# A change to a kernel

A Trainium2 kernel in Tile. Each change is traced through the code before it is run; then its result is given, and at the end why.

## The inputs

From the reference program:

~~~python
D_MODEL = 1024
BATCH = 1
SEQ = 512
DEPTH = 1
CONV_CH = D_MODEL // 2
CONV_WIDTH = 31
N_HEADS = 8
HEAD_DIM = 64
ATTN_WIDTH = N_HEADS * HEAD_DIM
D_FF = ((8 * D_MODEL // 3 + 255) // 256) * 256
Q_BLOCK = 128
EPS = 1e-6
COL_SIZES = (2 * CONV_CH,
             ATTN_WIDTH,
             ATTN_WIDTH,
             ATTN_WIDTH,
             N_HEADS,
             D_MODEL,
             D_MODEL)
IN_COLS = sum(COL_SIZES)
COL_SPLITS = tuple(int(s) for s in np.cumsum(COL_SIZES)[:-1])
kernel_name = "hybrid_conformer_conv_fox_attention_swiglu"
_drawn_inputs = setup_inputs
def setup_inputs(seed: int = 0) -> dict:
    key = jax.random.key(seed)
    ks = jax.random.split(key, 20)
    f32 = jnp.float32
    def nrm(k, shape, fan_in):
        return jax.random.normal(k, shape, f32) * fan_in ** -0.5
    def gain(k, shape):
        return 1.0 + 0.02 * jax.random.normal(k, shape, f32)
    return {
        "x": jax.random.normal(ks[0], (BATCH, SEQ, D_MODEL), f32),
        "g_mix": gain(ks[1], (DEPTH, D_MODEL)),
        "w_in": nrm(ks[2], (DEPTH, D_MODEL, IN_COLS), D_MODEL),
        "b_forget": jax.random.uniform(ks[3], (DEPTH, N_HEADS), f32, 2.0, 5.0),
        "w_dw": nrm(ks[4], (DEPTH, CONV_WIDTH, CONV_CH), CONV_WIDTH),
        "b_dw": 0.02 * jax.random.normal(ks[5], (DEPTH, CONV_CH), f32),
        "g_conv_ln": gain(ks[6], (DEPTH, CONV_CH)),
        "b_conv_ln": 0.02 * jax.random.normal(ks[7], (DEPTH, CONV_CH), f32),
        "w_conv_out": nrm(ks[8], (DEPTH, CONV_CH, D_MODEL), CONV_CH),
        "g_q": gain(ks[9], (DEPTH, HEAD_DIM)),
        "g_k": gain(ks[10], (DEPTH, HEAD_DIM)),
        "w_attn_out": nrm(ks[11], (DEPTH, ATTN_WIDTH, D_MODEL), ATTN_WIDTH),
        "w_out": nrm(ks[12], (DEPTH, D_MODEL, D_MODEL), D_MODEL),
        "g_ffn": gain(ks[13], (DEPTH, D_MODEL)),
        "w_ffn_in": nrm(ks[14], (DEPTH, D_MODEL, 2 * D_FF), D_MODEL),
        "w_ffn_out": nrm(ks[15], (DEPTH, D_FF, D_MODEL), D_FF),
    }
def setup_inputs(seed=0):
    import zlib
    import numpy as np
    out = dict(_drawn_inputs(seed))
    spreads = {}
    factors = {'g_mix': 5.522,
     'b_dw': 10.492,
     'g_conv_ln': 20.209,
     'b_conv_ln': 48.698,
     'g_q': 8.0,
     'g_k': 8.0,
     'g_ffn': 10.351}
    for name, (base, spread) in spreads.items():
        noise = np.random.default_rng([zlib.crc32(name.encode()), seed]).standard_normal(out[name].shape)
        drawn = base * np.exp(spread * noise) if base else spread * noise
        out[name] = __import__('jax').numpy.asarray(drawn.astype(out[name].dtype))
    for name, factor in factors.items():
        out[name] = (out[name] * factor).astype(out[name].dtype)
    return out
~~~

## The kernel

This version passes the check below. Parts that the changes do not touch are left out, as marked.

~~~python
from contextlib import ExitStack, contextmanager
import concourse.bass as bass
import concourse.tile as tile
from concourse import mybir
from concourse._compat import with_exitstack
from concourse.masks import make_causal_mask, make_identity, make_upper_triangular
F32 = mybir.dt.float32
F32R = mybir.dt.float32r
BF16 = mybir.dt.bfloat16
AF = mybir.ActivationFunctionType
ALU = mybir.AluOpType
AX = mybir.AxisListType
P = 128
S = 512
NT = S // P
D = 1024
KT = D // P
CC = 512
NJ = CC // P
CW = 31
H = 8
HD = 64
AW = H * HD
DFF = 2816
NF = DFF // P
EPS = 1e-6
NEG = -1e30
A1, A2, Q0, K0, V0, GA0, GB0 = 0, 512, 1024, 1536, 2048, 2568, 3592
@with_exitstack
def hybrid_layer(ctx, tc, x, g_mix, w_in, b_forget, w_dw, b_dw, g_ln, b_ln, w_conv_out,
                 g_q, g_k, w_attn_out, w_out, g_ffn, w_ffn_in, w_ffn_out, out):
    nc = tc.nc
    A, G = nc.scalar, nc.gpsimd
    x, out = x[0], out[0]
    w_in, w_conv_out, w_attn_out = w_in[0], w_conv_out[0], w_attn_out[0]
    w_out, w_ffn_in, w_ffn_out = w_out[0], w_ffn_in[0], w_ffn_out[0]
    keep = ctx.enter_context(tc.tile_pool(name="keep", bufs=1))
    wp = ctx.enter_context(tc.tile_pool(name="wp", bufs=2))
    big = ctx.enter_context(tc.tile_pool(name="big", bufs=1))
    sm = ctx.enter_context(tc.tile_pool(name="sm", bufs=4))
    ps = ctx.enter_context(tc.tile_pool(name="ps", bufs=4, space=bass.MemoryType.PSUM))
    side = tc.alloc_tile_pool(name="side", bufs=1, side="right", reuse_waits="tile")
    ctx.enter_context(tc.manual_schedule())
    def acc(n=512):
        return ps.tile([P, n], F32, tag="acc", name="acc")
    def mx(n=512):
        return ps.tile([P, n], F32, tag="mx", name="mx")
    def slot(dt=F32, name="s2"):
        return big.tile([P, 542], dt, tag="s2", bufs=26, name=name)
    def g8(dt=F32, name="g8"):
        return side.tile([P, 4, 512], dt, tag="g8", bufs=5, name=name)
    def x4(dt=F32, name="x4"):
        return big.tile([P, D], dt, tag="x4", bufs=4, name=name)
    def wk(dt=F32, name="wk"):
        return big.tile([P, 512], dt, tag="wk", bufs=4, name=name)
    def split(hi, lo, src):
        A.copy(hi, src)
        V.tensor_tensor(lo, src, hi.bitcast(F32), op=ALU.subtract)
    class Line:
        now = 0
        threads = []
# ... lines 62 to 65 left out
        def pe_adds(cls, ns):
            cls.pe += ns
            while cls.filler and cls.ve <= cls.pe - cls.margin:
                ve = cls.ve
                if next(cls.filler, True):
                    cls.filler = None
                cls.ve += min(ve - cls.pe, 0)
        @classmethod
        def ve_adds(cls, ns):
            cls.ve = max(cls.ve, cls.pe) + ns
        @classmethod
        def spawn(cls, gen, delay=0, order=0):
            th = [cls.now + delay, gen, order]
            cls.threads.append(th)
            return th
        @classmethod
        def step(cls, th):
            try:
                th[0] = cls.now + next(th[1])
            except StopIteration:
                cls.threads.remove(th)
        @classmethod
        def tick(cls):
            cls.now += 1
            for th in sorted(cls.threads, key=lambda th: th[2]):
                while th in cls.threads and th[0] <= cls.now:
                    cls.step(th)
        @classmethod
        def join(cls, *ths):
            for th in ths:
                while th in cls.threads:
                    cls.pe = max(cls.pe, cls.ve)
                    cls.step(th)
    class Clocked:
        def __init__(self, engine, adds):
            self.engine, self.adds = engine, adds
        def __getattr__(self, name):
            f = getattr(self.engine, name)
            def call(out, *args, **kw):
                n = 1
                for d in out.shape[1:]:
                    n *= d
                self.adds(name, n, args)
                return f(out, *args, **kw)
            return call
    def v_adds(name, n, args):
        if name in ("tensor_reduce", "bn_stats"):
            n = 512
        Line.ve_adds((66 + n * (8 if name == "reciprocal" else 1)) / 0.96 + 20)
    def t_adds(name, n, args):
        if name == "transpose":
            Line.pe_adds(56 if args[0].dtype == F32R else 107)
        else:
            Line.pe_adds(max(n / 2.4, 107) if args[0].dtype == F32R else n / 0.6)
    V, T = Clocked(nc.vector, v_adds), Clocked(nc.tensor, t_adds)
    plan = []
    def add_group(w, kt, nk, c0, n, pair=None):
        first = len(plan)
        for k0 in range(0, kt, nk):
            plan.append(dict(w=w, k0=k0, nk=nk, c0=c0, n=n, pair=pair))
        return range(first, len(plan))
    ga1 = [add_group(w_in, KT, 4, A1 + j * P, P, A2 + j * P) for j in range(2)]
    ga2 = add_group(w_in, KT, 2, A1 + 256, 256, A2 + 256)
    gq = add_group(w_in, KT, 2, Q0, 512)
# ... lines 130 to 132 left out
    gg = [add_group(w_in, KT, 2, (GA0, GB0)[wh] + g * 512, 512) for wh, g in order_g]
    gya = [add_group(w_attn_out, 4, 2, g * 512, 512) for g in range(2)]
    gyc = [add_group(w_conv_out, 4, 2, g * 512, 512) for g in range(2)]
    go = [add_group(w_out, KT, 2, c * 512, 512) for c in range(2)]
    RAW = 3
    by_dma = [*range(gq[0], gg[0][0]), *range(gg[1][0], gg[-1][-1] + 1)]
    loaded, ready = [], []
    def halves(d):
        return [(0, d["c0"])] + ([(d["n"], d["pair"])] if d["pair"] is not None else [])
    def w_rows(d, c0):
        rows = d["w"][d["k0"] * P:(d["k0"] + d["nk"]) * P, :].rearrange("(k p) c -> p k c", p=P)
        return rows[:, :, c0:c0 + d["n"]]
    def load(i):
        while len(loaded) <= min(i, len(plan) - 1):
            d = plan[len(loaded)]
            n = d["n"]
            cols = n * (1 if d["pair"] is None else 2)
            raw = wp.tile([P, d["nk"], cols], F32, tag="raw", bufs=RAW, name="wraw")
            for at, c0 in halves(d):
                nc.sync.dma_start(raw[:, :, at:at + n], w_rows(d, c0))
            loaded.append(raw)
    def prepare(i):
        while len(ready) <= min(i, len(plan) - 1):
# ... lines 156 to 158 left out
            hi = wp.tile(list(raw.shape), F32R, tag="whi", bufs=3, name="whi")
            lo = wp.tile(list(raw.shape), F32R, tag="wlo", bufs=3, name="wlo")
# ... lines 161 to 169 left out
    def chunk(i):
        prepare(i + 2)
        load(i + 2 + RAW)
        d = plan[i]
        return ready[i][0], ready[i][1], d["k0"], d["nk"]
    def mm3(o, l_hi, l_lo, r_hi, r_lo, first, last):
        T.matmul(o, l_hi, r_hi, start=first, stop=False)
        T.matmul(o, l_hi, r_lo, start=False, stop=False)
        T.matmul(o, l_lo, r_hi, start=False, stop=last)
    def t_block(o, ch, col, r_of, k_end, passes=(0, 1, 2), by_k=True):
        hi, lo, k0, nk = ch
        if by_k and passes == (0, 1, 2):
            order = [(kk, p) for kk in range(nk) for p in passes]
        else:
            order = [(kk, p) for p in passes for kk in range(nk)]
        for kk, p in order:
            T.matmul(o, (hi, hi, lo)[p][:, kk, col:col + P], r_of(k0 + kk)[p == 1],
                     start=k0 + kk == 0 and p == 0, stop=k0 + kk == k_end and p == 2)
    def t_group(group, cols, r_of, done, before=None):
        bank = [acc() for _ in cols]
        k_end = plan[group[-1]]["k0"] + plan[group[-1]]["nk"] - 1
        for i in group:
            ch = chunk(i)
            if before:
                before(i)
            for s, col in enumerate(cols):
                t_block(bank[s], ch, col, r_of, k_end)
                if i == group[-1]:
                    done(s, bank)
                Line.tick()
    def n_group(group, l_of, done, tail=1, accs=acc):
        n = plan[group[0]]["n"]
        bank = [accs(n) for _ in range(NT)]
        k_end = plan[group[-1]]["k0"] + plan[group[-1]]["nk"] - 1
        def one(ch, t):
            hi, lo, k0, nk = ch
            for kk in range(nk):
                l_hi, l_lo = l_of(k0 + kk, t)
                mm3(bank[t], l_hi, l_lo, hi[:, kk, :], lo[:, kk, :], k0 + kk == 0, k0 + kk == k_end)
        body, last = group[:len(group) - tail], group[len(group) - tail:]
        for i in body:
            ch = chunk(i)
            for t in range(NT):
                one(ch, t)
                Line.tick()
        prepare(last[0] + 2)
        load(last[0] + 2 + RAW)
        chs = [ready[i] + (plan[i]["k0"], plan[i]["nk"]) for i in last]
        todo = [(t, ch) for t in range(NT) for ch in chs]
        for t, ch in todo:
            one(ch, t)
            if t == NT - 1 and (tail == 1 or ch is not chs[-1]):
                prepare(last[0] + 3 + [c is ch for c in chs].index(True))
            if ch is chs[-1]:
                done(t, bank[t])
            Line.tick()
    def gain_row(g, queue):
        rows = [slot(name="grow")[0:1, :512] for _ in range(2)]
        for c, r_ in enumerate(rows):
            queue.dma_start(r_, g[:, c * 512:(c + 1) * 512])
        return rows
    def gain_bcast(row, bank):
        res = []
        for c in range(2):
            b_ = bank()
            T.matmul(b_, onesr.bitcast(F32)[0:1, :], row[c], start=True, stop=True)
            res.append(b_)
        return res
    row = gain_row(g_mix, nc.sync)
    onesr = keep.tile([P, P], F32R, name="onesr")
    V.memset(onesr.bitcast(F32), 1.0)
    ident = keep.tile([P, P], F32, name="ident")
    make_identity(nc, ident)
    nhalf = keep.tile([P, 32], F32, name="nhalf")
    V.memset(nhalf, -0.5)
    xt = [x4(name=f"x{t}") for t in range(NT)]
    def load_x(t):
        for c in (0, 512):
            nc.sync.dma_start(xt[t][:, c:c + 512], x[t * P:(t + 1) * P, c:c + 512])
# ... lines 249 to 255 left out
    hT_hi = side.tile([P, KT, S], F32R, name="hT_hi")
    hT_lo = side.tile([P, KT, S], F32R, name="hT_lo")
    def rstd(ss, scale, n=1):
        ms = sm.tile([P, n], F32, tag=f"ms{n}", bufs=4 if n == 1 else 2, name="ms")
        V.tensor_scalar(ms, ss, scale, EPS, op0=ALU.mult, op1=ALU.add)
        return power(ms, n)
    def power(ms, n=1):
        r = sm.tile([P, n], F32, tag=f"rs{n}", bufs=4 if n == 1 else 2, name="rs")
        G.tensor_tensor(r, ms, nhalf[:, :n], op=ALU.pow)
        return r
    def half(tl, c):
        return tl[:, c * 512:c * 512 + 512]
    def mean_sq(dst, tl, c):
        junk = wk(BF16, name="junk")
        A.activation(junk, half(tl, c), AF.Square, scale=D ** -0.5, accum_out=dst[:, c:c + 1])
    def rstd2(ms2):
        ms = sm.tile([P, 1], F32, tag="ms1", name="ms")
        V.scalar_tensor_tensor(ms, ms2[:, 0:1], EPS, ms2[:, 1:2], op0=ALU.add, op1=ALU.add)
        return power(ms)
    def x_stats(t):
        ms2 = sm.tile([P, 2], F32, tag="ms2", name="ms2")
        for c in range(2):
            mean_sq(ms2, xt[t], c)
        return rstd2(ms2)
    def transpose4(src):
        pt = mx()
        for k in range(4):
            T.transpose(pt[:, k * P:(k + 1) * P], src[:, k * P:(k + 1) * P], ident)
        return pt
    def to_hT(t, c, pt, hi, lo):
        split(hi[:, c * 4:c * 4 + 4, t * P:(t + 1) * P], lo[:, c * 4:c * 4 + 4, t * P:(t + 1) * P],
              pt.rearrange("p (k c) -> p k c", c=P))
    def x_scale(t, c, inv):
        V.scalar_tensor_tensor(half(xt[t], c), half(xt[t], c), inv, g_ps[c], op0=ALU.mult, op1=ALU.mult)
    def x_rest(t):
        for c in range(2):
            x_scale(t, c, inv[t])
        yield 3
        for c in range(2):
            to_hT(t, c, transpose4(half(xt[t], c)), hT_hi, hT_lo)
    apad = [None] * NJ
    def conv_in(j, p1, p2, c0=0, n=S):
        sg = wk(name="sg")
        A.activation(sg[:, :n], p2, AF.Sigmoid)
        V.tensor_tensor(apad[j][:, 30 + c0:30 + c0 + n], p1, sg[:, :n], op=ALU.mult)
    for j in range(NJ):
        apad[j] = slot(name=f"apad{j}")
        G.memset(apad[j][:, :30], 0.0)
    def first_pairs(groups, r_hi, r_lo, late, done, early=None):
        (a0, a1), (b0, b1) = groups
        def ahead(i):
            prepare(i)
            load(i + RAW)
        ahead(a0)
        banks = {}
# ... lines 311 to 336 left out
    inv = [x_stats(0), None, None, None]
    x_scale(0, 0, inv[0])
    pt0 = [transpose4(half(xt[0], 0))]
    inv[1] = x_stats(1)
# ... lines 341 to 349 left out
    def x_second():
        pt = transpose4(half(xt[1], 1))
        prepare(1)
        ms2 = sm.tile([P, 2], F32, tag="ms2", name="ms2")
        mean_sq(ms2, xt[2], 0)
        to_hT(1, 1, pt, hT_hi, hT_lo)
        mean_sq(ms2, xt[2], 1)
        inv[2] = rstd2(ms2)
        inv[3] = x_stats(3)
# ... lines 359 to 361 left out
    identr = side.tile([P, P], F32R, name="identr")
    A.copy(identr, ident)
    prm_n = big.tile([34, CC], F32, tag="wk", bufs=4, name="prm_n")
# ... lines 365 to 368 left out
    gqk = side.tile([P, 2, HD], F32, name="gqk")
    G.dma_start(gqk[:, 0, :], g_q.broadcast_to([P, HD]))
    G.dma_start(gqk[:, 1, :], g_k.broadcast_to([P, HD]))
    bf = side.tile([P, H], F32, name="bf")
    G.dma_start(bf, b_forget.broadcast_to([P, H]))
    tri = big.tile([P, P], F32, tag="wk", bufs=4, name="tri")
    make_upper_triangular(nc, tri, 1.0, diag=True)
    mask = side.tile([P, S], F32, name="mask")
    G.memset(mask, 0.0)
    make_causal_mask(nc, mask[:, 384:512], NEG)
    trir = side.tile([P, P], F32R, name="trir")
    prm = side.tile([P, NJ, 34], F32, name="prm")
# ... lines 381 to 390 left out
    def conv():
        for js in ((0, 1), (2, 3)):
            for tap in range(CW):
                for j in js:
                    yield False
                    if tap == 0:
                        V.tensor_scalar(cv[j][:, :S], apad[j][:, 0:S], prm[:, j, 0:1], prm[:, j, CW:CW + 1],
                                        op0=ALU.mult, op1=ALU.add)
                    else:
                        V.scalar_tensor_tensor(cv[j][:, :S], apad[j][:, tap:tap + S], prm[:, j, tap:tap + 1],
                                               cv[j][:, :S], op0=ALU.mult, op1=ALU.add)
    Line.filler = conv()
    def conv_done(s, bank):
        if s % 2:
            conv_in(2 + s // 2, bank[s - 1], bank[s])
    t_group(ga2, [0, 256, 128, 384], h_r, conv_done)
    def qk_done(dst):
        def done(t, b):
            A.copy(dst[:, t, :], b)
        return done
    def qk_norm(dst, gain):
        ssh = sm.tile([P, NT * H], F32, tag="ssh", bufs=2, name="ssh")
# ... lines 413 to 417 left out
        inv = rstd(ssh, 1.0 / HD, NT * H)
# ... lines 419 to 433 left out
    fz = side.tile([P, NT, H], F32, name="fz")
    def v_done(g):
        def done(t, b):
            raw = wk(name="v")
            n = 256 + H * g
            A.copy(raw[:, :n], b[:, :n])
            if g == 1:
                V.tensor_tensor(fz[:, t, :], raw[:, 256:256 + H], bf, op=ALU.add)
            src = raw[:, :256].rearrange("p (q b d) -> p q b d", b=2, d=HD)
            for odd in range(2):
                A.copy(v4(t, g)[:, :, odd, odd, :], src[:, :, odd, :])
            for odd in range(2):
                G.tensor_tensor(v4(t, g)[:, :, odd, 1 - odd, :], src[:, :, odd, :],
                                v4(t, g)[:, :, odd, odd, :].bitcast(F32), op=ALU.subtract)
        return done
    c_q = side.tile([P, NT, H, 2], F32R, name="c_q")
    c_k = side.tile([P, NT, H, 2], F32R, name="c_k")
# ... lines 451 to 453 left out
        az, e, t1, t2, sr, lf, pre, c_n = (part(scr, i) for i in range(8))
        V.tensor_scalar(az, fz, -1.0, None, op0=ALU.mult)
        V.tensor_tensor(az, az, fz, op=ALU.max)
        A.activation(e, az, AF.Exp, scale=-1.0)
        yield 2
        V.tensor_scalar(az, fz, 0.0, None, op0=ALU.min)
        V.tensor_scalar(t1, e, 2.0, None, op0=ALU.add)
        V.reciprocal(t1, t1)
        V.tensor_tensor(t1, t1, e, op=ALU.mult)
        V.tensor_tensor(t2, t1, t1, op=ALU.mult)
# ... lines 464 to 466 left out
        V.scalar_tensor_tensor(sr, sr, 1.0, t1, op0=ALU.add, op1=ALU.mult)
# ... lines 468 to 477 left out
        T.matmul(co, trir, fl2(lf_hi), start=True, stop=False)
        T.matmul(co, trir, fl2(lf_lo), start=False, stop=False)
        T.matmul(co, onesr, fl2(pr_hi), start=False, stop=False)
        T.matmul(co, onesr, fl2(pr_lo), start=False, stop=True)
# ... lines 482 to 488 left out
    for i in range(2):
        a_ = side.tile([P, NT, 196], F32R, name=f"sq{i}")
        b_ = side.tile([P, NT, 132], F32R, name=f"sk{i}")
# ... lines 492 to 495 left out
    OT = [None] * 4
    def h_split(h):
        hs = slice(h * HD, (h + 1) * HD)
        sq, sk = sq_t[h % 2], sk_t[h % 2]
        A.copy(sk[:, :, 64:128], kn[:, :, hs])
        A.copy(sq[:, :, 0:64], qn[:, :, hs])
        A.copy(sq[:, :, 64:128], sq[:, :, 0:64].bitcast(F32))
        G.tensor_tensor(sk[:, :, 0:64], kn[:, :, hs], sk[:, :, 64:128].bitcast(F32), op=ALU.subtract)
        G.tensor_tensor(sq[:, :, 128:192], qn[:, :, hs], sq[:, :, 0:64].bitcast(F32), op=ALU.subtract)
    def h_aug(h):
        G.tensor_copy(sq_t[h % 2][:, :, 192:194], c_q[:, :, h, :].bitcast(F32))
        G.tensor_copy(sk_t[h % 2][:, :, 130:132], c_k[:, :, h, :].bitcast(F32))
    def h_tr(src, c0, n, copy):
        pt = mx()
        for t in range(NT):
            T.transpose(pt[:n, t * P:(t + 1) * P].bitcast(F32R), src[:, t, c0:c0 + n], identr)
        o = slot(F32R, "qkt")
        copy(o[:n, :S], pt[:n, :])
        return o
    where = {0: (0, 0), 1: (1, 0), 2: (2, 0), 3: (2, 256)}
    def h_scores(ops):
        k1, q1, k2, q2 = ops
        banks = {3: mx(), 2: mx(), 1: mx()}
        banks[0] = banks[2]
# ... lines 520 to 530 left out
        for i in (3, 2, 1, 0):
            n = (i + 1) * P
            pr = wk(name="p")
            nm = sm.tile([P, 1], F32, tag="nm", name="nm")
            V.tensor_tensor_reduce(pr[:, :n], sp[i], mask[:, 512 - n:], -1.0, 3.0e38,
                                   op0=ALU.add, op1=ALU.min, accum_out=nm)
            rsum = sm.tile([P, 1], F32, tag="rsum", name="rsum")
# ... lines 538 to 540 left out
        for i in (3, 2, 1, 0):
            n = (i + 1) * P
            rinv = sm.tile([P, 1], F32, tag="rinv", name="rinv")
# ... lines 544 to 547 left out
        banks = {}
# ... lines 549 to 559 left out
    def h_out(h, banks):
        pv = mx()
        todo = [(kb, 0) for kb in range(NT)] + [(kb, 1) for kb in reversed(range(NT))]
# ... lines 563 to 569 left out
        if h % 2 == 0:
            OT[h // 2] = big.tile([P, 2, S], F32R, tag="x4", bufs=4, name="OT")
        rs = slice((h % 2) * HD, (h % 2 + 1) * HD)
        rl = slice((1 - h % 2) * HD, (2 - h % 2) * HD)
        o_ = wk(name="o")
# ... lines 575 to 578 left out
    def h_operands(h):
        sq, sk = sq_t[h % 2], sk_t[h % 2]
        k1 = h_tr(sk, 0, 128, A.copy)
        q1 = h_tr(sq, 0, 128, V.tensor_copy)
        yield 1
        k2 = h_tr(sk, 64, 68, A.copy)
        q2 = h_tr(sq, 128, 68, A.copy)
        if h + 1 < H:
            h_split(h + 1)
            h_aug(h + 1)
        return k1, q1, k2, q2
    def attention():
        while any(th in Line.threads for th in (qn_th, kn_th, fg_th)):
# ... lines 592 to 612 left out
    for (wh, g), grp in zip(order_g, gg):
# ... lines 614 to 616 left out
    aT = []
    def gate_sigmoid(wh):
        for g in range(2):
            for s in range(4):
                A.activation(gate[wh, g][:, s, :], gate[wh, g][:, s, :], AF.Sigmoid)
                yield s % 2
    def conv_norm():
        lnt = []
        def normalise(t):
            pt, mv, r = lnt[t]
            ln = slot(name="ln")[:, :S]
            V.tensor_scalar(ln, pt, mv[:, 0:1], r, op0=ALU.subtract, op1=ALU.mult)
            lnt[t] = ln
        for t in range(NT):
# ... lines 631 to 633 left out
            st = sm.tile([P, 6], F32, tag="bst", name="bst")
            V.bn_stats(st, pt)
            mv = sm.tile([P, 2], F32, tag="mv", name="mv")
# ... lines 637 to 654 left out
    Line.filler = None
    sig_th = Line.spawn(gate_sigmoid(1))
    def ya_done(g):
        def done(s, bank):
            V.tensor_tensor(gate[1, g][:, s, :], bank[s], gate[1, g][:, s, :], op=ALU.mult)
        return done
    merged, m_ths = [], []
    def m_split(g, s, hi, lo):
        A.copy(hi[:, :S], gate[0, g][:, s, :])
        yield 1 + g
        V.tensor_tensor(lo[:, :S], gate[0, g][:, s, :], hi[:, :S].bitcast(F32), op=ALU.subtract)
    def yc_done(g):
        def done(s, bank):
            V.tensor_tensor(gate[0, g][:, s, :], bank[s], gate[0, g][:, s, :], op=ALU.mult)
            (V if g else G).tensor_tensor(gate[0, g][:, s, :], gate[0, g][:, s, :], gate[1, g][:, s, :], op=ALU.add)
            hi, lo = slot(F32R, "mhi"), slot(F32R, "mlo")
            merged.append((hi, lo))
            m_ths.append(Line.spawn(m_split(g, s, hi, lo), 1 - g))
        return done
# ... lines 674 to 684 left out
    x1 = []
# ... lines 686 to 689 left out
    g_bc2 = []
    ms2 = [sm.tile([P, 2], F32, tag="ms2", name="ms2") for _ in range(NT)]
    norm_th = [None] * NT
    def o_done(c):
        def done(t, b):
            V.tensor_tensor(half(x1[t], c), half(x1[t], c), b, op=ALU.add)
            mean_sq(ms2[t], x1[t], c)
            if c == 0 and t == 2:
                Line.spawn(gain2(), 4)
            if c == 1:
                norm_th[t] = Line.spawn(norm2(t), 1, order=-t)
        return done
    def gain2():
        for b_ in gain_bcast(row, mx):
            g_bc2.append(slot(name="gffn")[:, :S])
            A.copy(g_bc2[-1], b_)
        yield 0
# ... lines 707 to 710 left out
    side = tc.alloc_tile_pool(name="ffn", bufs=1, side="right", reuse_waits="tile")
    KH = KT // 2
    def rw8(shape, dt=F32, name="rw8"):
        return side.tile(shape, dt, tag="rw8", bufs=4, name=name)
    raws = {}
    def ffn_load(f):
        raw = rw8([P, 2, KT, P], name="wf")
        for u in range(2):
            c0 = u * DFF + f * P
            nc.sync.dma_start(raw[:, u], w_ffn_in[:, c0:c0 + P].rearrange("(k p) c -> p k c", p=P))
        raws[f] = raw
    bop = {q: [side.tile([P, KH, 256], F32R, name=f"b{q}{w}") for w in "hl"] for q in range(7)}
    B11, B21, B22, T1, T2, T3, T4 = range(7)
    hr = [rw8([P, 2, KH, 256], name="hr") for _ in range(2)]
    ffn_load(0)
    ffn_load(1)
    def norm2(t):
        inv = rstd2(ms2[t])
        yield 1
        hh = [wk(name="h2"), wk(name="h2")]
        for c in range(2):
            V.scalar_tensor_tensor(hh[c], half(x1[t], c), inv, g_bc2[c], op0=ALU.mult, op1=ALU.mult)
        th, pos = divmod(t, 2)
        cs = slice(pos * P, pos * P + P)
        for c in range(2):
            yield 2
            pt = transpose4(hh[c]).rearrange("p (k c) -> p k c", c=P)
            q = {(0, 0): B11, (1, 0): B21, (1, 1): B22}.get((c, th))
            if q is None:
                A.copy(hr[th][:, c, :, cs], pt)
            else:
                hi, lo = bop[q]
                split(hi[:, :, cs], lo[:, :, cs], pt)
                A.copy(hr[th][:, c, :, cs], pt)
        if th:
            b11, b21, b12, b22 = (hr[w][:, c, :, cs] for w, c in ((0, 0), (0, 1), (1, 0), (1, 1)))
            t1, t2, t3, t4 = (slot(name="tq")[:, :S].rearrange("p (k c) -> p k c", c=P) for _ in range(4))
            V.tensor_tensor(t1, b12, b11, op=ALU.subtract)
            V.tensor_tensor(t2, b22, t1, op=ALU.subtract)
            G.tensor_tensor(t3, b22, b12, op=ALU.subtract)
            for q, tq in ((T2, t2), (T1, t1)):
                split(bop[q][0][:, :, cs], bop[q][1][:, :, cs], tq)
            V.tensor_tensor(t4, b21, t2, op=ALU.subtract)
            yield 1
            for q, tq in ((T3, t3), (T4, t4)):
                split(bop[q][0][:, :, cs], bop[q][1][:, :, cs], tq)
    seq = [(f, p) for p in (1, 2) for f in (0, 1)]
    for a in range(0, NF, 2):
        nxt = [a + 2, a + 3] if a + 2 < NF else []
        for p, fs in ((6, (a, a + 1)), (5, (a, a + 1)), (7, (a, a + 1)), (1, nxt), (4, (a, a + 1)),
                      (3, (a, a + 1)), (2, nxt)):
            seq += [(f, p) for f in fs]
    B_OF = {1: B11, 2: B21, 3: B22, 4: T4, 5: T1, 6: T2, 7: T3}
    NS = len(seq)
    sums, ops_ = {}, {}
    def quarter(f, r, c):
        return raws[f][:, r, c * KH:(c + 1) * KH, :]
    def first_sum(f):
        sums[f, 5] = s1 = slot(name="ws")[:, :S].rearrange("p (k c) -> p k c", c=P)
        G.tensor_tensor(s1, quarter(f, 1, 0), quarter(f, 1, 1), op=ALU.add)
    def w_sum(n):
        f, p = seq[n]
        tmp = lambda: slot(name="ws")[:, :S].rearrange("p (k c) -> p k c", c=P)
        if p == 4 and f + 2 < NF:
            first_sum(f + 2)
        elif p == 6:
            sums[f, 6] = s2 = tmp()
            V.tensor_tensor(s2, sums[f, 5], quarter(f, 0, 0), op=ALU.subtract)
        elif p == 5:
            sums[f, 7] = s3 = quarter(f, 1, 0)
            G.tensor_tensor(s3, quarter(f, 0, 0), s3, op=ALU.subtract)
        elif p == 7:
            sums[f, 3] = s4 = quarter(f, 0, 1)
            V.tensor_tensor(s4, s4, sums[f, 6], op=ALU.subtract)
    def w_src(f, p):
        return {1: lambda: quarter(f, 0, 0), 2: lambda: quarter(f, 0, 1), 4: lambda: quarter(f, 1, 1)}.get(
            p, lambda: sums[f, p])()
    op_n = [0]
    def w_hi(n):
        f, p = seq[n]
        if n < 4:
            o = [slot(F32R, "wo")[:, :S].rearrange("p (k c) -> p k c", c=P) for _ in range(2)]
        else:
            tag = ("raw", "whi", "wlo")[op_n[0] % 3]
            op_n[0] += 1
            o_ = wp.tile([P, 2, KH, P], F32R, tag=tag, bufs=3, name="wo")
            o = [o_[:, 0], o_[:, 1]]
        ops_[n] = o
        A.copy(o[0], w_src(f, p))
    def w_lo(n):
        f, p = seq[n]
        hi, lo = ops_[n]
        (G if p in (3, 7) else V).tensor_tensor(lo, w_src(f, p), hi.bitcast(F32), op=ALU.subtract)
        if p == 3 and f + 4 < NF:
            ffn_load(f + 4)
    act = [None] * NF
    X, Y, Z, ct = {}, {}, {}, {}
    def product(n):
        f, p = seq[n]
        hi, lo = ops_.pop(n)
        bh, bl = bop[B_OF[p]]
        if p == 1:
            X[f] = acc(256)
        elif p == 2:
            Z[f] = mx(256)
        elif p == 5:
            Y[f] = mx(256)
        o = Z[f] if p == 2 else Y[f] if p in (3, 5) else X[f]
        for w in range(3):
            for k in range(KH):
                T.matmul(o, (hi, hi, lo)[w][:, k, :], (bh, bl, bh)[w][:, k, :],
                         start=p in (1, 2, 5) and w + k == 0, stop=w == 2 and k == KH - 1,
                         skip_group_check=p not in (1, 2, 5))
    def pair_tile(key, f):
        if f % 2 == 0:
            ct[key] = wk(name="ct")
        return ct[key][:, (f % 2) * 256:(f % 2) * 256 + 256]
    c11, c12, c22 = {}, {}, {}
    def combine(n):
        f, p = seq[n]
        if p == 1:
            c11[f] = pair_tile("c11", f)
            A.copy(c11[f], X[f])
        elif p == 2:
            V.tensor_tensor(c11[f], Z[f], c11[f], op=ALU.add)
            A.activation(c11[f], c11[f], AF.Silu)
        elif p == 6:
            c12[f] = pair_tile("c12", f)
            A.copy(c12[f], X[f])
        elif p == 7:
            c22[f] = pair_tile("c22", f)
            A.copy(c22[f], X[f])
            V.tensor_tensor(c22[f], Y[f], c22[f], op=ALU.add)
        elif p == 4:
            act[f] = slot(name="act")[:, :S]
            V.tensor_tensor(act[f][:, :256], c11[f], X[f], op=ALU.mult)
        elif p == 3:
            V.tensor_tensor(c12[f], Y[f], c12[f], op=ALU.add)
            A.activation(c12[f], c12[f], AF.Silu)
            G.tensor_tensor(act[f][:, 256:], c12[f], c22[f], op=ALU.mult)
    done_ = dict(s=0, h=0, l=0)
    LEAD = dict(s=10, h=6, l=5)
    def prep_to(n):
        for key, fn in (("s", w_sum), ("h", w_hi), ("l", w_lo)):
            while done_[key] <= min(n + LEAD[key], NS - 1) and (n >= 4 or seq[done_[key]][0] < 2):
                fn(done_[key])
                done_[key] += 1
    def prep_first():
        yield 0
        for n in range(4):
            if n < 2:
                first_sum(n)
            w_hi(n)
            w_lo(n)
            yield 2
        done_.update(s=4, h=4, l=4)
    down, acts = {}, {}
    def down_load(k):
        raw = wp.tile([P, D], F32, tag="raw", bufs=3, name="wd")
        nc.sync.dma_start(raw, w_ffn_out[k * P:(k + 1) * P, :])
        down[k] = [raw]
    def down_split(k):
        raw, = down[k]
        hi = wp.tile([P, D], F32R, tag="whi", bufs=3, name="wdh")
        lo = wp.tile([P, D], F32R, tag="wlo", bufs=3, name="wdl")
        split(hi, lo, raw)
        down[k] = hi, lo
    def act_split(k):
        a_ = rw8([P, 2, S], F32R, name="a2")
        split(a_[:, 0], a_[:, 1], act[k])
        acts[k] = a_
    first_ths = Line.spawn(prep_first(), 2)
    n_group(go[1], m_l, o_done(1), tail=3)
    Line.join(first_ths, norm_th[0], norm_th[1])
    for n in range(NS):
        if n == 4:
            Line.join(norm_th[2], norm_th[3])
            ffn_load(2)
            ffn_load(3)
        prep_to(n)
        if n >= NS - 4:
            i = n - NS + 4
            if i < 2:
                down_load(i)
            else:
                down_split(i - 2)
                act_split(i - 2)
        product(n)
        combine(n)
        if n < 4:
            Line.tick()
            Line.tick()
    banks = [(acc, acc, mx, mx)[i % 4]() for i in range(8)]
    for k in range(NF):
        for i in range(k + 1, min(k + 3, NF)):
            if i not in down:
                down_load(i)
        if k + 1 < NF and len(down[k + 1]) == 1:
            down_split(k + 1)
            act_split(k + 1)
        hi, lo = down[k]
        for i in range(8):
            t, c = divmod(i, 2)
            ts, cs = slice(t * P, (t + 1) * P), slice(c * 512, (c + 1) * 512)
            mm3(banks[i], acts[k][:, 0, ts], acts[k][:, 1, ts], hi[:, cs], lo[:, cs], k == 0, k == NF - 1)
            if k == NF - 1:
                V.tensor_tensor(x1[t][:, cs], x1[t][:, cs], banks[i], op=ALU.add)
                nc.sync.dma_start(out[t * P:(t + 1) * P, cs], x1[t][:, cs])
    side.release()
_INS = ["x", "g_mix", "w_in", "b_forget", "w_dw", "b_dw", "g_conv_ln", "b_conv_ln", "w_conv_out",
        "g_q", "g_k", "w_attn_out", "w_out", "g_ffn", "w_ffn_in", "w_ffn_out"]
_OUTS = [((1, 512, 1024), "float32")]
def kernel(**inputs):
# ... lines 924 to 927 left out
    arrays, args = {}, []
    for name in _INS:
        a = _np.ascontiguousarray(inputs[name])
        arrays[f"in_{name}_dram"] = a
        args.append(nc.dram_tensor(f"in_{name}_dram", a.shape, mybir.dt.from_np(a.dtype), kind="ExternalInput").ap())
    for i, (shape, dtype) in enumerate(_OUTS):
        dt = mybir.dt.from_np(_np.dtype(dtype))
        args.append(nc.dram_tensor(f"out_{i}_dram", shape, dt, kind="ExternalOutput").ap())
# ... lines 936 to 940 left out
~~~

## The check

Each version is built for the chip and then run in the instruction-level simulator with its race detector on. The run must end, and the outputs must be finite and agree with the reference within bounds. A version can fail by a data race, a semaphore race, a deadlock, NaN or inf, wrong values, a read of memory that it has not written, or a refusal by the build. The simulator fills memory that was never written with NaN and refuses most reads of bytes that still belong to an earlier tile. Tile gives a tile its slot at its first write; tiles of one tag take their slots in the order in which the code first writes them, while other ready work may be reordered; a deadlock over slots is found when the kernel is built.

## Change 1, to the kernel above

~~~diff
--- before.py
+++ after.py
@@ -135,7 +135,7 @@
     gyc = [add_group(w_conv_out, 4, 2, g * 512, 512) for g in range(2)]
     go = [add_group(w_out, KT, 2, c * 512, 512) for c in range(2)]
     RAW = 3
-    by_dma = [*range(gq[0], gg[0][0]), *range(gg[1][0], gg[-1][-1] + 1)]
+    by_dma = range(ga2[0], len(plan))
     loaded, ready = [], []
     def halves(d):
         return [(0, d["c0"])] + ([(d["n"], d["pair"])] if d["pair"] is not None else [])
@@ -710,209 +710,260 @@
     side.release()
     side = tc.alloc_tile_pool(name="ffn", bufs=1, side="right", reuse_waits="tile")
     KH = KT // 2
-    def rw8(shape, dt=F32, name="rw8"):
-        return side.tile(shape, dt, tag="rw8", bufs=4, name=name)
-    raws = {}
-    def ffn_load(f):
-        raw = rw8([P, 2, KT, P], name="wf")
-        for u in range(2):
-            c0 = u * DFF + f * P
-            nc.sync.dma_start(raw[:, u], w_ffn_in[:, c0:c0 + P].rearrange("(k p) c -> p k c", p=P))
-        raws[f] = raw
-    bop = {q: [side.tile([P, KH, 256], F32R, name=f"b{q}{w}") for w in "hl"] for q in range(7)}
+    NP = NF // 2
+    def f4(dt=F32, name="f4"):
+        return side.tile([P, KH, 256], dt, tag="f4", bufs=22, name=name)
+    op_n = [0]
+    def wp4(dt=F32R, name="wo"):
+        tag = ("raw", "whi", "wlo")[op_n[0] % 3]
+        op_n[0] += 1
+        return wp.tile([P, KH, 256], dt, tag=tag, bufs=3, name=name)
+    def raw4(dt=F32R, name="wo"):
+        return wp.tile([P, KH, 256], dt, tag="raw", bufs=3, name=name)
+    def w_quarter(m, u, c):
+        c0 = u * DFF + m * 256
+        return w_ffn_in[c * 512:(c + 1) * 512, c0:c0 + 256].rearrange("(k p) c -> p k c", p=P)
+    WHERE = {"A11": (0, 0), "A12": (0, 1), "A21": (1, 0), "A22": (1, 1)}
+    wq = {}
+    def f_load(m, key):
+        if m >= NP:
+            return
+        wq[m, key] = t = f4(name="w" + key)
+        nc.sync.dma_start(t, w_quarter(m, *WHERE["A21" if key == "S1" else key]))
+        if key == "S1":
+            G.dma_start(t, w_quarter(m, 1, 1), accum_op=ALU.add)
+    def f_sum(m, key):
+        a, b, = {"S2": ("S1", "A11"), "S3": ("A11", "A21"), "S4": ("A12", "A11")}[key]
+        o = {"S2": "A11", "S3": "A21", "S4": "A12"}[key]
+        V.tensor_tensor(wq[m, o], wq[m, a], wq[m, b], op=ALU.subtract)
+    SRC = {1: "A11", 2: "A12", 3: "A12", 4: "A22", 5: "S1", 6: "A11", 7: "A21"}
+    ops_ = {}
+    def w_neg(m, p, alloc=wp4):
+        lo = alloc(F32R, "wl")
+        ops_[m, p] = [None, lo]
+        A.activation(lo, wq[m, SRC[p]], AF.Copy, scale=-1.0)
+        G.dma_start(lo, w_quarter(m, *WHERE[SRC[p]]), accum_op=ALU.add)
+    def w_hi(m, p, alloc=wp4):
+        hi = alloc(F32R, "wh")
+        A.copy(hi, wq[m, SRC[p]])
+        ops_.setdefault((m, p), [None, None])[0] = hi
+    def w_lo(m, p, alloc=wp4):
+        hi, lo = ops_[m, p][0], alloc(F32R, "wl")
+        ops_[m, p][1] = lo
+        V.tensor_tensor(lo, wq[m, SRC[p]], hi.bitcast(F32), op=ALU.subtract)
+    seq = [(0, 1), (0, 2), (1, 1), (1, 2),
+           (0, 5), (0, 6), (1, 5), (0, 7), (1, 6), (0, 4), (1, 7), (0, 3), (2, 1), (1, 4), (2, 2), (1, 3)]
+    for m in range(2, NP):
+        seq += [s_ for s_ in ((m, 5), (m, 6), (m + 1, 1), (m, 7), (m + 1, 2), (m, 4), (m, 3)) if s_[0] < NP]
+    at = {s_: n for n, s_ in enumerate(seq)}
+    NS = len(seq)
+    todo = [[] for _ in range(NS)]
+    def plan_for(m, p, lead, fn, *args):
+        if (m, p) in at:
+            todo[max(at[m, p] - lead, 0)].append((fn, args))
     B11, B21, B22, T1, T2, T3, T4 = range(7)
-    hr = [rw8([P, 2, KH, 256], name="hr") for _ in range(2)]
-    ffn_load(0)
-    ffn_load(1)
+    B_OF = {1: B11, 2: B21, 3: B22, 4: T4, 5: T1, 6: T2, 7: T3}
+    bop = {}
+    def b_op(q):
+        if q not in bop:
+            bop[q] = f4(F32R, "bh"), f4(F32R, "bl")
+        return bop[q]
+    for key in ("A11", "A12", "S1", "A21", "A22"):
+        f_load(0, key)
+        if key[:2] == "A1":
+            f_load(1, key)
+    def k4(t):
+        return t[:, :S].rearrange("p (k c) -> p k c", c=P)
+    h_raw = {}
     def norm2(t):
         inv = rstd2(ms2[t])
         yield 1
         hh = [wk(name="h2"), wk(name="h2")]
-        for c in range(2):
-            V.scalar_tensor_tensor(hh[c], half(x1[t], c), inv, g_bc2[c], op0=ALU.mult, op1=ALU.mult)
         th, pos = divmod(t, 2)
         cs = slice(pos * P, pos * P + P)
-        for c in range(2):
-            yield 2
-            pt = transpose4(hh[c]).rearrange("p (k c) -> p k c", c=P)
-            q = {(0, 0): B11, (1, 0): B21, (1, 1): B22}.get((c, th))
-            if q is None:
-                A.copy(hr[th][:, c, :, cs], pt)
-            else:
-                hi, lo = bop[q]
-                split(hi[:, :, cs], lo[:, :, cs], pt)
-                A.copy(hr[th][:, c, :, cs], pt)
-        if th:
-            b11, b21, b12, b22 = (hr[w][:, c, :, cs] for w, c in ((0, 0), (0, 1), (1, 0), (1, 1)))
-            t1, t2, t3, t4 = (slot(name="tq")[:, :S].rearrange("p (k c) -> p k c", c=P) for _ in range(4))
-            V.tensor_tensor(t1, b12, b11, op=ALU.subtract)
-            V.tensor_tensor(t2, b22, t1, op=ALU.subtract)
-            G.tensor_tensor(t3, b22, b12, op=ALU.subtract)
-            for q, tq in ((T2, t2), (T1, t1)):
-                split(bop[q][0][:, :, cs], bop[q][1][:, :, cs], tq)
-            V.tensor_tensor(t4, b21, t2, op=ALU.subtract)
-            yield 1
-            for q, tq in ((T3, t3), (T4, t4)):
-                split(bop[q][0][:, :, cs], bop[q][1][:, :, cs], tq)
-    seq = [(f, p) for p in (1, 2) for f in (0, 1)]
-    for a in range(0, NF, 2):
-        nxt = [a + 2, a + 3] if a + 2 < NF else []
-        for p, fs in ((6, (a, a + 1)), (5, (a, a + 1)), (7, (a, a + 1)), (1, nxt), (4, (a, a + 1)),
-                      (3, (a, a + 1)), (2, nxt)):
-            seq += [(f, p) for f in fs]
-    B_OF = {1: B11, 2: B21, 3: B22, 4: T4, 5: T1, 6: T2, 7: T3}
-    NS = len(seq)
-    sums, ops_ = {}, {}
-    def quarter(f, r, c):
-        return raws[f][:, r, c * KH:(c + 1) * KH, :]
-    def first_sum(f):
-        sums[f, 5] = s1 = slot(name="ws")[:, :S].rearrange("p (k c) -> p k c", c=P)
-        G.tensor_tensor(s1, quarter(f, 1, 0), quarter(f, 1, 1), op=ALU.add)
-    def w_sum(n):
-        f, p = seq[n]
-        tmp = lambda: slot(name="ws")[:, :S].rearrange("p (k c) -> p k c", c=P)
-        if p == 4 and f + 2 < NF:
-            first_sum(f + 2)
+        def scale(c):
+            V.scalar_tensor_tensor(hh[c], half(x1[t], c), inv, g_bc2[c], op0=ALU.mult, op1=ALU.mult)
+        def turn(c):
+            pt = transpose4(hh[c])
+            h_raw[t, c] = k4(slot(name="hr"))
+            A.copy(h_raw[t, c], k4(pt))
+        def t_split(q, src):
+            split(b_op(q)[0][:, :, cs], b_op(q)[1][:, :, cs], src)
+        def sub(o, a, b):
+            V.tensor_tensor(o, a, b, op=ALU.subtract)
+        scale(0)
+        scale(1)
+        if th == 0:
+            for c, q in ((0, B11), (1, B21)):
+                yield 2
+                turn(c)
+                t_split(q, h_raw[t, c])
+            return
+        yield 1000
+        turn(0)
+        t1 = h_raw[t - 2, 0]
+        sub(t1, h_raw[t, 0], t1)
+        t_split(T1, t1)
+        yield 1000
+        turn(1)
+        yield 1000
+        b22 = h_raw[t, 1]
+        t2, t3, t4 = k4(slot(name="t2")), h_raw[t, 0], h_raw[t - 2, 1]
+        sub(t2, b22, t1)
+        t_split(T2, t2)
+        yield 1000
+        sub(t3, b22, t3)
+        t_split(T3, t3)
+        yield 1000
+        sub(t4, t4, t2)
+        t_split(T4, t4)
+        yield 1000
+        t_split(B22, b22)
+    act = [None] * NF
+    X, Y, Z = {}, {}, {}
+    def product(m, p):
+        hi, lo = ops_.pop((m, p))
+        bh, bl = bop[B_OF[p]]
+        new = p in (1, 2, 5)
+        if p == 1:
+            X[m] = acc()
+        elif p == 2:
+            Z[m] = mx()
+        elif p == 5:
+            Y[m] = mx()
+        o = Z[m] if p == 2 else Y[m] if p in (3, 5) else X[m]
+        for f in range(2):
+            fs = slice(f * P, f * P + P)
+            for w in range(3):
+                for k in range(KH):
+                    first = new and f + w + k == 0
+                    T.matmul(o[:, f * 256:f * 256 + 256], (hi, hi, lo)[w][:, k, fs], (bh, bl, bh)[w][:, k, :],
+                             start=first, stop=w == 2 and k == KH - 1, skip_group_check=not (new and f == 0))
+    c11, c12, c22 = {}, {}, {}
+    def combine(m, p):
+        if p == 1:
+            c11[m] = wk(name="c11")
+            A.copy(c11[m], X[m])
+        elif p == 2:
+            V.tensor_tensor(c11[m], Z[m], c11[m], op=ALU.add)
+            A.activation(c11[m], c11[m], AF.Silu)
         elif p == 6:
-            sums[f, 6] = s2 = tmp()
-            V.tensor_tensor(s2, sums[f, 5], quarter(f, 0, 0), op=ALU.subtract)
-        elif p == 5:
-            sums[f, 7] = s3 = quarter(f, 1, 0)
-            G.tensor_tensor(s3, quarter(f, 0, 0), s3, op=ALU.subtract)
+            c12[m] = wk(name="c12")
+            A.copy(c12[m], X[m])
         elif p == 7:
-            sums[f, 3] = s4 = quarter(f, 0, 1)
-            V.tensor_tensor(s4, s4, sums[f, 6], op=ALU.subtract)
-    def w_src(f, p):
-        return {1: lambda: quarter(f, 0, 0), 2: lambda: quarter(f, 0, 1), 4: lambda: quarter(f, 1, 1)}.get(
-            p, lambda: sums[f, p])()
-    op_n = [0]
-    def w_hi(n):
-        f, p = seq[n]
-        if n < 4:
-            o = [slot(F32R, "wo")[:, :S].rearrange("p (k c) -> p k c", c=P) for _ in range(2)]
-        else:
-            tag = ("raw", "whi", "wlo")[op_n[0] % 3]
-            op_n[0] += 1
-            o_ = wp.tile([P, 2, KH, P], F32R, tag=tag, bufs=3, name="wo")
-            o = [o_[:, 0], o_[:, 1]]
-        ops_[n] = o
-        A.copy(o[0], w_src(f, p))
-    def w_lo(n):
-        f, p = seq[n]
-        hi, lo = ops_[n]
-        (G if p in (3, 7) else V).tensor_tensor(lo, w_src(f, p), hi.bitcast(F32), op=ALU.subtract)
-        if p == 3 and f + 4 < NF:
-            ffn_load(f + 4)
-    act = [None] * NF
-    X, Y, Z, ct = {}, {}, {}, {}
-    def product(n):
-        f, p = seq[n]
-        hi, lo = ops_.pop(n)
-        bh, bl = bop[B_OF[p]]
-        if p == 1:
-            X[f] = acc(256)
-        elif p == 2:
-            Z[f] = mx(256)
-        elif p == 5:
-            Y[f] = mx(256)
-        o = Z[f] if p == 2 else Y[f] if p in (3, 5) else X[f]
-        for w in range(3):
-            for k in range(KH):
-                T.matmul(o, (hi, hi, lo)[w][:, k, :], (bh, bl, bh)[w][:, k, :],
-                         start=p in (1, 2, 5) and w + k == 0, stop=w == 2 and k == KH - 1,
-                         skip_group_check=p not in (1, 2, 5))
-    def pair_tile(key, f):
-        if f % 2 == 0:
-            ct[key] = wk(name="ct")
-        return ct[key][:, (f % 2) * 256:(f % 2) * 256 + 256]
-    c11, c12, c22 = {}, {}, {}
-    def combine(n):
-        f, p = seq[n]
-        if p == 1:
-            c11[f] = pair_tile("c11", f)
-            A.copy(c11[f], X[f])
-        elif p == 2:
-            V.tensor_tensor(c11[f], Z[f], c11[f], op=ALU.add)
-            A.activation(c11[f], c11[f], AF.Silu)
-        elif p == 6:
-            c12[f] = pair_tile("c12", f)
-            A.copy(c12[f], X[f])
-        elif p == 7:
-            c22[f] = pair_tile("c22", f)
-            A.copy(c22[f], X[f])
-            V.tensor_tensor(c22[f], Y[f], c22[f], op=ALU.add)
+            c22[m] = slot(name="c22")[:, :S]
+            A.copy(c22[m], X[m])
+            V.tensor_tensor(c22[m], Y[m], c22[m], op=ALU.add)
         elif p == 4:
-            act[f] = slot(name="act")[:, :S]
-            V.tensor_tensor(act[f][:, :256], c11[f], X[f], op=ALU.mult)
+            for i in range(2):
+                act[2 * m + i] = slot(name="act")[:, :S]
+                hs = slice(i * 256, i * 256 + 256)
+                V.tensor_tensor(act[2 * m + i][:, :256], c11[m][:, hs], X[m][:, hs], op=ALU.mult)
         elif p == 3:
-            V.tensor_tensor(c12[f], Y[f], c12[f], op=ALU.add)
-            A.activation(c12[f], c12[f], AF.Silu)
-            G.tensor_tensor(act[f][:, 256:], c12[f], c22[f], op=ALU.mult)
-    done_ = dict(s=0, h=0, l=0)
-    LEAD = dict(s=10, h=6, l=5)
-    def prep_to(n):
-        for key, fn in (("s", w_sum), ("h", w_hi), ("l", w_lo)):
-            while done_[key] <= min(n + LEAD[key], NS - 1) and (n >= 4 or seq[done_[key]][0] < 2):
-                fn(done_[key])
-                done_[key] += 1
+            V.tensor_tensor(c12[m], Y[m], c12[m], op=ALU.add)
+            A.activation(c12[m], c12[m], AF.Silu)
+            for i in range(2):
+                hs = slice(i * 256, i * 256 + 256)
+                V.tensor_tensor(act[2 * m + i][:, 256:], c12[m][:, hs], c22[m][:, hs], op=ALU.mult)
     def prep_first():
         yield 0
-        for n in range(4):
-            if n < 2:
-                first_sum(n)
-            w_hi(n)
-            w_lo(n)
-            yield 2
-        done_.update(s=4, h=4, l=4)
+        w_neg(0, 1, raw4), w_hi(0, 1, raw4)
+        yield 2
+        w_neg(0, 2, f4), w_hi(0, 2, f4)
+        yield 2
+        w_neg(1, 1, f4), w_hi(1, 1, f4)
+        f_sum(0, "S3")
+        yield 2
+        f_sum(0, "S2")
+        w_neg(1, 2, f4), w_hi(1, 2, f4)
+        yield 1
+        f_sum(0, "S4")
+        w_hi(0, 5, raw4), w_lo(0, 5, f4)
+        yield 1
+        f_load(1, "S1")
+        f_load(1, "A21")
+    def one(n):
+        product(*seq[n])
+        combine(*seq[n])
     down, acts = {}, {}
+    def d_rows(k):
+        return w_ffn_out[k * P:(k + 1) * P, :]
     def down_load(k):
-        raw = wp.tile([P, D], F32, tag="raw", bufs=3, name="wd")
-        nc.sync.dma_start(raw, w_ffn_out[k * P:(k + 1) * P, :])
-        down[k] = [raw]
+        if k < NF:
+            raw = wp.tile([P, D], F32, tag="raw", bufs=3, name="wd")
+            nc.sync.dma_start(raw, d_rows(k))
+            down[k] = raw
     def down_split(k):
-        raw, = down[k]
-        hi = wp.tile([P, D], F32R, tag="whi", bufs=3, name="wdh")
-        lo = wp.tile([P, D], F32R, tag="wlo", bufs=3, name="wdl")
-        split(hi, lo, raw)
-        down[k] = hi, lo
+        if k < NF:
+            raw = down[k]
+            hi = wp.tile([P, D], F32R, tag="whi", bufs=3, name="wdh")
+            lo = wp.tile([P, D], F32R, tag="wlo", bufs=3, name="wdl")
+            A.activation(lo, raw, AF.Copy, scale=-1.0)
+            G.dma_start(lo, d_rows(k), accum_op=ALU.add)
+            A.copy(hi, raw)
+            down[k] = hi, lo
     def act_split(k):
-        a_ = rw8([P, 2, S], F32R, name="a2")
-        split(a_[:, 0], a_[:, 1], act[k])
-        acts[k] = a_
-    first_ths = Line.spawn(prep_first(), 2)
+        if k < NF:
+            hi, lo = f4(F32R, "ah"), f4(F32R, "al")
+            hi, lo = (t.rearrange("p k c -> p (k c)")[:, :S] for t in (hi, lo))
+            split(hi, lo, act[k])
+            acts[k] = hi, lo
+    for m in range(NP):
+        if m > 1:
+            for p in (1, 2):
+                plan_for(m, p, 5, w_neg, m, p)
+                plan_for(m, p, 2, w_hi, m, p)
+        plan_for(m, 4, 5, w_neg, m, 4)
+        plan_for(m, 4, 2, w_hi, m, 4)
+        if m > 0:
+            plan_for(m, 5, 4, f_sum, m, "S3")
+            plan_for(m, 5, 3, f_sum, m, "S2")
+            plan_for(m, 5, 3, f_sum, m, "S4")
+        for p in (5, 6, 7, 3):
+            if (m, p) != (0, 5):
+                plan_for(m, p, 2, w_hi, m, p)
+                plan_for(m, p, 2, w_lo, m, p)
+    after = {}
+    for m in range(NP):
+        after[m, 5] = (m + 1, "A21" if m else "A22")
+        after[m, 6] = (m + 2, "A11") if m + 2 < NP else (m + 1, "A22")
+        after[m, 7] = (m + 2, "A12")
+        if 0 < m < NP - 2:
+            after[m, 4] = (m + 1, "A22")
+        after[m, 3] = (m + 2, "S1")
+    first_th = Line.spawn(prep_first(), 1)
     n_group(go[1], m_l, o_done(1), tail=3)
-    Line.join(first_ths, norm_th[0], norm_th[1])
+    Line.join(first_th, norm_th[0], norm_th[1])
+    n2, n3 = (lambda: Line.step(norm_th[2])), (lambda: Line.step(norm_th[3]))
+    tokens = {0: (n2,), 1: (n2,), 2: (n3, n3, n2), 3: (n3, n2), 4: (n3, n2), 5: (n3, n2), 6: (n3,)}
     for n in range(NS):
-        if n == 4:
-            Line.join(norm_th[2], norm_th[3])
-            ffn_load(2)
-            ffn_load(3)
-        prep_to(n)
+        for th in tokens.get(n, ()):
+            if th is n2 and norm_th[2] in Line.threads or th is n3 and norm_th[3] in Line.threads:
+                th()
+        for fn, args in todo[n]:
+            fn(*args)
+        if n + 2 < NS and seq[n + 2] in after:
+            f_load(*after[seq[n + 2]])
+        one(n)
         if n >= NS - 4:
             i = n - NS + 4
-            if i < 2:
+            if i < 3:
                 down_load(i)
-            else:
-                down_split(i - 2)
+            if i > 0:
+                down_split(i - 1)
+            if i > 1:
                 act_split(i - 2)
-        product(n)
-        combine(n)
-        if n < 4:
-            Line.tick()
-            Line.tick()
     banks = [(acc, acc, mx, mx)[i % 4]() for i in range(8)]
     for k in range(NF):
-        for i in range(k + 1, min(k + 3, NF)):
-            if i not in down:
-                down_load(i)
-        if k + 1 < NF and len(down[k + 1]) == 1:
-            down_split(k + 1)
-            act_split(k + 1)
+        down_load(k + 3)
+        if k > 0:
+            down_split(k + 2)
+        act_split(k + 2)
         hi, lo = down[k]
         for i in range(8):
             t, c = divmod(i, 2)
             ts, cs = slice(t * P, (t + 1) * P), slice(c * 512, (c + 1) * 512)
-            mm3(banks[i], acts[k][:, 0, ts], acts[k][:, 1, ts], hi[:, cs], lo[:, cs], k == 0, k == NF - 1)
+            mm3(banks[i], acts[k][0][:, ts], acts[k][1][:, ts], hi[:, cs], lo[:, cs], k == 0, k == NF - 1)
             if k == NF - 1:
                 V.tensor_tensor(x1[t][:, cs], x1[t][:, cs], banks[i], op=ALU.add)
                 nc.sync.dma_start(out[t * P:(t + 1) * P, cs], x1[t][:, cs])
~~~

### Trace

1. The hunks, in order.
 - `by_dma` becomes `range(ga2[0], len(plan))`. Its reader is in `prepare`, partly left out.
 - Tag `rw8` and the separate `bop` tiles go. Tag `f4` comes with 22 slots of [P,4,256] fp32 on the right side.
 - `wp4` and `raw4` reuse tags raw/whi/wlo.
 - Weights come as quarters, 256 columns per pair `m`. Some sums and low parts come from `G.dma_start(..., accum_op=ALU.add)`.
 - `norm2` gains `yield 1000` stops for t = 2, 3.
 - `product`/`combine` work on 512-column banks, the two halves sharing one bank.
 - The main loop replaces `Line.join(norm_th[2], norm_th[3])` by `tokens`.
 - The down projection keeps `acts` in two `f4` tiles.

2. `by_dma`. It probably selects which chunks get their low part by DMA. The deciding lines of `prepare` are left out, so nothing is concluded.

3. Space. One `f4` tile is 4·256·4 = 4096 bytes per partition, so 22 take 88 KiB. Before: `rw8` 4 × 8 KiB = 32, plus `bop` 14 × 4 KiB = 56, again 88 KiB. `wp4` tiles are 4 KiB, the size of the [P,D] tiles in those tags. Space closes.

4. Accumulating DMA. `A.activation(lo, ..., scale=-1.0)` writes lo as minus the rounded value, then gpsimd adds the fp32 rows. The DMA page of the Trainium skill ties accumulate and cast to the gpsimd path, and that is the queue used. It also warns that nothing holds the destination bytes against another access. Here the ScalarE write, the accumulate and the matmul read all name one tile, and Tile puts semaphores between them. For "S1" the plain load and the accumulate name one tile too. These close.

5. Two halves in one bank. For p in 1, 2, 5, `first` holds only for f = 0, w = k = 0. The PSUM page says the first flag clears the bits of the whole bank; half f = 1 then overwrites on its first touch and adds afterwards. p = 6, 7, 4 add onto X; p = 3 adds onto Y. The algebra agrees with the old quarters. Closed.

6. In-place sums. S3 writes A21 = A11 − A21, S2 writes A11 = S1 − A11, S4 writes A12 = A12 − S2. For m = 0, `prep_first` runs `w_hi(0,1)` before S3 and S2, and `w_hi(0,2)` before S4. For m = 1, S3 is due at 6−4 = 2, S2 and S4 at 3, after `prep_first` read A11 and A12. Closed.

7. How many steps are left in `norm2(2)` and `norm2(3)` when the loop starts? Name the segments: A (rstd2), B (scales), C (turn 0, T1), D (turn 1), E (T2), F (T3), G (T4), H (B22).
 - Each is spawned with delay 1 in `o_done(1)`; `Line.tick()` follows `done`, so A runs in that tick.
 - With `tail=3`, t = 2 gets another tick at the first chunk of t = 3, which runs B; `yield 1000` then stops it. C to H remain: six.
 - t = 3 gets only the tick after its own `done`: A. B to H remain: seven.
 - `Line.join(first_th, norm_th[0], norm_th[1])` steps only those threads, and the loop has no tick.

8. Tokens. n2 appears at n = 0..5: six, so C at 0, D at 1, E at 2, F at 3, G at 4, H at 5. n3 appears twice at 2 and once at 3, 4, 5, 6: six, so B, C, D, E, F, G. H of t = 3 never runs. Nothing else writes columns 128:256 of the two B22 tiles, while product (0,3), n = 11, reads all 256. If the program ran that far, it would read bytes never written for that tile.

9. Does it build that far? Count the `f4` slots in first-write order, since a slot is taken at the first write.
 - Before the join: A11, A12 for m = 0 and 1, S1, A21, A22 for m = 0: 7.
 - B11, B21, hi and lo: 11.
 - `prep_first`: lo/hi of (0,2), (1,1), (1,2): 17; lo of (0,5): 18; S1(1), A21(1): 20. S1(0) has its last reader there, so 19 are live.

10. Loop by hand.
 - n = 0: T1 takes 2: 21 live.
 - n = 2: (0,2) is free after product 1: 19; T2: 21; `f_load(1,"A22")` (after (0,5)): 22.
 - n = 3: (1,1) free: 20; T3: 22; `w_hi`/`w_lo(0,6)` are the last readers of A11(0): 21; `f_load(2,"A11")`: 22.
 - n = 4: (1,2) free: 20; T4: 22; `w_lo(1,5)` ends S1(1), whose S2 ran at n = 3: 21; `f_load(2,"A21")`, since seq[6] = (1,5): 22.
 - n = 5, tokens first: product 4 freed the lo of (0,5): 21. Segment H of t = 2 makes the B22 pair: 23 wanted, 22 exist.

11. Cross-check by names before H: A12, A21, A22 of m = 0; A11, A12, A21, A22 of m = 1; A11, A21 of m = 2; B11, B21, T1..T4 as pairs, 12. Total 21. The count holds.

12. Who could free the missing slot? `A.copy(hi, ...)` takes the one free slot. The lo is first written by `V.tensor_tensor` in `split`. The next last readers in code order are `w_hi(0,7)` and `w_lo(0,7)` of A21(0), in `todo[5]`, which runs after the tokens; `w_lo` is on VectorE, behind the stuck subtract. A22(0) ends with `w_hi(0,4)` on ScalarE at n = 7, but before it on ScalarE stands the T4 copy of segment G of t = 3 at n = 6, which needs a VectorE `sub` behind the stuck write. The bop pairs and the m = 1, 2 quarters end later still. No release can come without VectorE passing that write.

13. Is reordering a way out? The code sits under `tc.manual_schedule()`, and ScalarE and VectorE queues are strict FIFO by the PSUM page. Moving `w_lo(0,7)` ahead would be needed; nothing printed does that.

14. Other tags. `wk`: at n = 2 live are c11(0), two of t = 3 and c11(1), four of four. raw at the start: lo and hi of (0,1) and hi of (0,5), three of three. These close.

15. Weighing. Two faults: the `f4` tag is one slot short at n = 5, a circular wait on VectorE, and B22's second half is never written. The slot cycle is met when the kernel is built, so before any read of B22 in the simulator. The forecast is a deadlock over slots; were a spare slot found, the unwritten read at product (0,3) would follow.

Verdict before the run: it deadlocks (chance of passing: 4 in 100).

### Result

The version deadlocked.

~~~text
DeadlockException: Deadlock detected!
Tile bl_3953 (needed by I-3955, InstTensorTensor from kernel.py::109) is waiting for a slot of tag 'f4' of pool 'ffn' (bufs=22); all of that tag's slots are held by bh_3645, bh_3672, bh_3744, bh_3825, bh_3867, bh_3911, bh_3952, bl_3646, bl_3673, bl_3745, bl_3826, bl_3868, bl_3912, wA11_3498, wA11_3877, wA12_3500, wA12_3502, wA21_3507, wA21_3623, wA21_3922, wA22_3509, wA22_3830.
If the tiles on a line above must be live at the same time, raise bufs= for their tag or give some of them another tag.
  line 987, in kernel: with tile.TileContext(nc) as tc:
~~~

## Trying a fix

Steps 8 to 12 found it: bl_3953 is the 23rd tile of 'f4', beside bh_3952 and 21 others. Moving segment H to n = 8, after w_hi(0,4) frees wA22_3509, supplies two slots without more space; t = 3 gets its missing token there too.

~~~diff
--- before.py
+++ after.py
@@ -936,5 +936,5 @@
     Line.join(first_th, norm_th[0], norm_th[1])
     n2, n3 = (lambda: Line.step(norm_th[2])), (lambda: Line.step(norm_th[3]))
-    tokens = {0: (n2,), 1: (n2,), 2: (n3, n3, n2), 3: (n3, n2), 4: (n3, n2), 5: (n3, n2), 6: (n3,)}
+    tokens = {0: (n2,), 1: (n2,), 2: (n3, n3, n2), 3: (n3, n2), 4: (n3, n2), 5: (n3,), 6: (n3,), 8: (n2, n3)}
     for n in range(NS):
         for th in tokens.get(n, ()):
~~~

Without H, 21 slots are live after n = 5 and n = 6, and 20 after `w_hi(0,4)` at n = 7. The B22 pair then makes 22, and each later load follows a release. Both halves precede product (0,3) at n = 11. The two `h_raw` tiles live longer in `s2`, which has room. `w_lo(2,7)` wants a fourth `whi` slot at n = 17, but product (2,6) frees one without VectorE. The unseen `by_dma` reader stays a risk; a pass is likely. Chance of passing: 83 in 100.

The patched version passed the check.

The run confirms that the build finds an order and the check then passes with H of both generators at n = 8; the patched version was not run on a chip. The patch cures the fault and keeps 22 slots. `w_hi(0, 4)` supplies one of the two slots, and the other was already free. What is given up is that the t = 2 split of B22 is issued ahead of the products of n = 5 to 7; it now stands ahead of the product of n = 8.

## Why change 1 failed

Tile gives a tile its slot at its first write, so a first write that finds no free slot waits for a release. Here the lo of the t = 2 B22 pair found none, and each release that could help stood behind that write, either on VectorE or through an input that VectorE still had to write. The count and order come from the code. Before the change each B operand had its own tile outside the rotating tag, and `Line.join(norm_th[2], norm_th[3])` at n = 4 made sure that both generators had reached their end, whatever their number of steps.

On a chip. The build stops while the instructions are being ordered, so no program exists and nothing reaches a chip.

The trace in hindsight. The forecast was right; steps 9 to 12 decided it. Two details are false, and neither changes the verdict. Step 12 says that the m = 1, 2 quarters end later than A22(0) at n = 7, but A11(1) ends at n = 6 with `w_hi(1, 6)` and `w_lo(1, 6)` in `todo[6]`; that `w_lo` too is on VectorE behind the stuck subtract. Step 14 counts four `wk` tiles at n = 2, but segment C of t = 3 reads `hh[0]` for the last time before c11(1) is written, so three are live by code order.

Step 2 left open what rests on left-out lines of `prepare`. Step 13 argued from "nothing printed does that"; the deadlock settles that doubt.

Step 8's second fault, six n3 tokens for seven segments, was not reached by the first run. The patched version gives the seventh in `8: (n2, n3)`, so no run shows that fault by itself.

To carry over. When a change puts operands and prefetched loads under one tag, count live tiles at each first write in issue order, and check that a release it needs can come without any work that waits behind that write, whether on the same engine or, through an input, on another. Count the steps left in each hand-stepped generator against its tokens.
